# Hybrid state-space and attention block followed by routed mixture of experts

A Trainium2 kernel in Tile, and a series of changes to it. Each change is traced through the code, then its result is given.

The kernel streams weight blocks through `wp`: `dma` loads a `raw` tile, `split` makes a high part on `act` and a remainder on `vec`, and `pe` sums the products in `acc` tiles of `pacc`. Generators such as `init_stats`, `ssm`, `scan` and `attention` are advanced alongside these blocks and signal one another through flags in `prog`; their short matmuls and transposes use the two-slot tags "bga" and "bgb". Large SBUF tiles share the one-slot pools of `U`, so a later tile takes over the slot of an earlier one. In the second half the 32 experts run in groups of four through `gather`, `gate_up`, `down` and `scatter`, and a runtime loop handles experts that exceed `CAP`. Tile derives the semaphores from reads and writes of tiles, and a tile's slot passes on only when all accesses of the earlier tile are done.

## The inputs

The reference program's inputs, by name, type and shape:

~~~text
x: float32 [1, 256, 2048]
attn_norm_g: float32 [1, 2048]
w_in: float32 [1, 2048, 8192]
lambda_re: float32 [1, 64, 64]
lambda_im: float32 [1, 64, 64]
log_dt: float32 [1, 64]
ssm_b_re: float32 [1, 64, 64, 16]
ssm_b_im: float32 [1, 64, 64, 16]
ssm_c_re: float32 [1, 64, 16, 64]
ssm_c_im: float32 [1, 64, 16, 64]
ssm_d: float32 [1, 1024]
w_glu: float32 [1, 1024, 1024]
q_norm_g: float32 [1, 128]
k_norm_g: float32 [1, 128]
w_branch_ssm: float32 [1, 1024, 2048]
w_branch_att: float32 [1, 1024, 2048]
w_out: float32 [1, 2048, 2048]
ffn_norm_g: float32 [1, 2048]
router_group_w: float32 [1, 2048, 4]
router_group_b: float32 [1, 4]
router_expert_w: float32 [1, 2048, 32]
router_expert_b: float32 [1, 32]
expert_w_gate: float32 [1, 32, 2048, 512]
expert_w_up: float32 [1, 32, 2048, 512]
expert_w_down: float32 [1, 32, 512, 2048]
~~~

## The kernel

This version passes the check below. Parts that the changes do not touch are left out, as marked.

~~~python
import math
from contextlib import ExitStack
import concourse.bass as bass
import concourse.tile as tile
from concourse import mybir
from concourse._compat import with_exitstack
from concourse.masks import make_identity
F32 = mybir.dt.float32
F32R = mybir.dt.float32r
I32 = mybir.dt.int32
AF = mybir.ActivationFunctionType
OP = mybir.AluOpType
AX = mybir.AxisListType
PSUM = bass.MemoryType.PSUM
P = 128
T = 256
D = 2048
EPS = 1e-6
NE = 32
CAP = 32
BIG = 1.0e4
U_LATE = (2, 1)
SHORT = 0.1
D_MERGE = 1
D_X2 = 2
D_ROUTE = 3
LN1 = -2
LN2 = -1
EX1 = -2
U_TR = 3
W0 = 22
SIN_AT = 13
HOLD = 8
X2_AT = 24
TAILB = (24, 24, 0, 0)
LSPLIT = 512
NEG = -1.0e30
MAGIC = 12582912.0
WARM = (36, 8)
class Meter:
    def __init__(self, eng, load, key):
        self.eng, self.load, self.key = eng, load, key
    def __getattr__(self, name):
        f = getattr(self.eng, name)
        def call(out, *args, **kw):
# ... lines 46 to 48 left out
            if self.key == "vec":
                fast = name in ("tensor_scalar", "tensor_copy")
                size = n
                if name == "tensor_reduce":
                    size = 1
                    for d in args[0].shape[1:]:
                        size *= d
                t = 0.065 + size * (0.00055 if fast else 0.00105) + (SHORT if n <= 40 else 0.0)
            elif self.key == "act":
                t = 0.1 + n * 0.00085
            elif name == "transpose":
                t = 0.11
            elif args[1].dtype == F32R:
                t = max(n, 256) / 2400.0
            else:
                t = 4 * n / 2400.0 * (out.shape[0] / 128.0)
                if out.shape[0] == P and n <= 256:
                    t += 0.107
            self.load[self.key] += t
# ... lines 68 to 70 left out
def hybrid_block(ctx, tc, A, out):
# ... lines 72 to 77 left out
    U = {i: ctx.enter_context(tc.tile_pool(name=f"u{i}", bufs=1)) for i in range(11) if i != 6}
    def unit(i, shape, dt, name):
        return U[i].tile(shape, dt, name=name, tag="u")
    def slot(h, shape, dt, name):
        return hp.tile(shape, dt, name=name, tag=f"h{h}")
    cp = ctx.enter_context(tc.tile_pool(name="cp", bufs=1))
    wctx = ExitStack()
    cq = wctx.enter_context(tc.tile_pool(name="cq", bufs=1))
    wp = wctx.enter_context(tc.tile_pool(name="wp", bufs=3))
    hp = wctx.enter_context(tc.tile_pool(name="hp", bufs=1))
    pacc = ctx.enter_context(tc.tile_pool(name="pacc", bufs=4, space=PSUM))
    pbg = ctx.enter_context(tc.tile_pool(name="pbg", bufs=2, space=PSUM))
    ctx.enter_context(tc.manual_schedule())
    def acc_tile(name="acc"):
        return pacc.tile([P, 512], F32, name=name, tag="acc")
    def bg_tile(k):
        return pbg.tile([P, 512], F32, name="bg" + "ab"[k], tag="bg" + "ab"[k])
    blocks = []
    def add_block(src, nk, begin, mm, fin):
        blocks.append((src, nk, begin, mm, fin))
    subs = []
    raw_t, hl_t = {}, {}
    def dma(i):
        if i >= len(subs):
            return
        src, s = subs[i][:2]
        raw_t[i] = wp.tile([P, 2, 512], F32, name="raw", tag="raw")
        sp.dma_start(raw_t[i], src[:, 2 * s:2 * s + 2, :])
    def split(i):
        if i >= len(subs):
            return
        raw = raw_t.pop(i)
        h = wp.tile([P, 2, 512], F32R, name="wh", tag="wh")
        l = wp.tile([P, 2, 512], F32R, name="wl", tag="wl")
        act.copy(h, raw)
        vec.tensor_tensor(l, raw, h, op=OP.subtract)
        hl_t[i] = (h, l)
    xh = unit(0, [P, 16, T], F32R, "xh")
    xl = unit(1, [P, 16, T], F32R, "xl")
    xT = unit(4, [P, 16, T], F32, "xT")
    g1 = cq.tile([P, 16], F32, name="g1")
    small = cq.tile([P, 3, 32], F32, name="lamdt")
    cq.tile([P, 88], F32, name="level")
    dsk = cq.tile([P, 16], F32, name="dsk")
    qkg = cq.tile([P, 2], F32, name="qkg")
    g2 = cp.tile([P, 16], F32, name="g2")
    wrg = cq.tile([P, 16, 36], F32, name="wrg")
    rbias = cp.tile([P, 36], F32, name="rbias")
    ones = cp.tile([P, P], F32, name="ones")
    vec.memset(ones, 1.0)
    tiny = cq.tile([P, 1], F32, name="tiny")
    act.activation(tiny, ones[:, 0:1], AF.Copy)
    ident = cp.tile([P, P], F32, name="ident")
    make_identity(nc, ident)
    uge = cq.tile([P, P], F32, name="uge")
    pool.affine_select(out=uge, in_=ones, pattern=[[-1, P]], compare_op=OP.is_ge, fill=0.0,
                       base=0, channel_multiplier=1)
    ult = cp.tile([P, P], F32, name="ult")
    pool.affine_select(out=ult, in_=ones, pattern=[[1, P]], compare_op=OP.is_gt, fill=0.0,
                       base=0, channel_multiplier=-1)
    nmask = cq.tile([P, P], F32, name="nmask")
    pool.memset(nmask, 0.0)
    pool.affine_select(out=nmask, in_=nmask, pattern=[[1, P]], compare_op=OP.is_gt, fill=NEG,
                       base=0, channel_multiplier=-1)
    dmask = cq.tile([P, 32], F32, name="dmask")
    pool.memset(dmask, 0.0)
    for i in range(4):
        pool.affine_select(out=dmask, in_=dmask, pattern=[[-1, 32]], compare_op=OP.not_equal, fill=1.0,
                           base=-32 * i, channel_multiplier=1)
    iota = cp.tile([P, 32], F32, name="iota")
    pool.iota(iota, pattern=[[1, 32]], base=0, channel_multiplier=0, allow_small_or_imprecise_dtypes=True)
    eidx = cp.tile([P, 1], F32, name="eidx")
    pool.iota(eidx, pattern=[[1, 1]], base=0, channel_multiplier=1, allow_small_or_imprecise_dtypes=True)
    iotan = cp.tile([P, 32], F32, name="iotan")
    vec.tensor_scalar(iotan, iota, -BIG, None, op0=OP.add)
    desc = cp.tile([P, 8], F32, name="desc")
    vec.tensor_scalar(desc, iota[:, 0:8], -1.0, 8.0, op0=OP.mult, op1=OP.add)
    def rsqrt(y, v, t):
        act.activation(t, v, AF.Sqrt)
        vec.reciprocal(y, t)
        vec.tensor_tensor(t, y, y, op=OP.mult)
        vec.tensor_tensor(t, t, v, op=OP.mult)
        vec.tensor_scalar(t, t, -0.5, 1.5, op0=OP.mult, op1=OP.add)
        vec.tensor_tensor(y, y, t, op=OP.mult)
    rstd = cq.tile([P, 2], F32, name="rstd")
    rstdp = cq.tile([P, 2], F32, name="rstdp")
    uy = unit(2, [P, 2, 8, T], F32, "uy")
    uS, yT = uy[:, 0].rearrange("p a (b c) -> p (a b) c", b=2), uy[:, 1]
    uT = uy[:, 0]
    uP = yT.rearrange("p (g a) (b t h) -> p (g a b) t h", g=4, a=2, b=4, t=2)
    prog = {"step": 0}
    def b_orient(src, nk, lh, ll, fin, flag=None, par=False):
        st = {}
        def begin():
            if flag:
                need(flag)
            st["a"] = [acc_tile() for _ in range(2)]
        def mm(s, h, l):
            last = s == nk // 2 - 1
            for t01 in ((0,), (1,)) if last else ((0, 1),):
                for x, w in ((lh, h), (ll, h), (lh, l)):
                    for kk in range(2):
                        k = 2 * s + kk
                        for t in t01:
                            tt = slice(t, T, 2) if par else slice(t * P, t * P + P)
                            pe.matmul(st["a"][t], x(k)[:, tt], w[:, kk], start=(k == 0 and w is h and x is lh),
                                      stop=(k == nk - 1 and w is l))
        add_block(src, nk, begin, mm, lambda: fin(st["a"]))
    def a_orient(src, nk, rh, rl, fin, banks, flag=None):
        st = {}
        def begin():
            if flag:
                need(flag)
            st["a"] = banks()
        def mm(s, h, l):
            for x, w in ((rh, h), (rl, h), (rh, l)):
                for kk in range(2):
                    k = 2 * s + kk
                    for m in range(4):
                        pe.matmul(st["a"][m][:, 0:T], w[:, kk, m * P:m * P + P], x(k),
                                  start=(k == 0 and w is h and x is rh), stop=(k == nk - 1 and w is l))
        add_block(src, nk, begin, mm, lambda: fin(st["a"]))
    acc4 = lambda: [acc_tile() for _ in range(4)]
    def u_fin(n):
        return lambda a: later(U_LATE[n], lambda: u_out(n)(a))
    def u_out(n):
        def f(a):
            need("rstd")
            for t in range(2):
                act.activation(uP[:, 16 * n:16 * n + 16, t], a[t].rearrange("p (g h) -> p g h", h=32), AF.Copy,
                               scale=rstdp[:, t:t + 1])
            for c in range(2):
                later(U_TR + c, lambda c=c: u_tr(2 * n + c))
        return f
    def u_tr(c):
        ps = bg_tile(c % 2)
        for i in range(4):
            b = 4 * c + i
            pe.transpose(ps[:, P * i:P * i + P], uP[:, 2 * b:2 * b + 2].rearrange("p g t h -> p (g t h)"), ident)
        act.copy(uS[:, 4 * c:4 * c + 4], ps.rearrange("p (i c) -> p i c", i=4))
        if c == 3:
            prog["u"] = True
    for n in range(2):
        b_orient(A["win"][n], 16, lambda k: xh[:, k], lambda k: xl[:, k], u_fin(n), par=True)
    nu = len(blocks)
    S = {}
    def qkv_fin(which, half):
        def f(a):
            if which == 0 and half == 0:
                S["vq"] = unit(9, [P, 4, 1024], F32, "vq")
                S["qk"] = unit(3, [P, 2, 2, 1024], F32, "qk")
            if which == 2 and half == 0:
                S["v"] = S["vq"][:, 0:2]
            for t in range(2):
                dst = (S["v"][:, t] if which == 2 else S["qk"][:, which, t])[:, 512 * half:512 * half + 512]
                act.activation(dst, a[t], AF.Copy, scale=rstd[:, t:t + 1])
            prog[("qkv", which, half)] = True
        return f
    for which in range(3):
        for half in range(2):
            b_orient(A["win"][2 + 2 * which + half], 16, lambda k: xh[:, k], lambda k: xl[:, k], qkv_fin(which, half))
    def gate_fin(which, n):
        def f(a):
            if n == 0:
                need("qkT" if which == 1 else "att")
                S["gate", which] = unit(3 if which == 1 else 4, [P, 2, D], F32, f"gate{which}")
            for t in range(2):
                act.activation(S["gate", which][:, t, 512 * n:512 * n + 512], a[t], AF.Sigmoid,
                               scale=rstd[:, t:t + 1])
        return f
    for n in range(4):
        b_orient(A["win"][12 + n], 16, lambda k: xh[:, k], lambda k: xl[:, k], gate_fin(1, n))
    YA = {}
    def att_fin(n):
        def f(a):
            c = slice(512 * n, 512 * n + 512)
            for t in range(2):
                g = S["gate", 1][:, t, c]
                vec.tensor_tensor(g, a[t], g, op=OP.mult)
        return f
# ... lines 258 to 262 left out
        def f(a):
            if n == 0:
                ys = unit(7, [P, 2, 8, T], F32R, "ys")
                S["ys"] = (ys[:, 0], ys[:, 1])
            for m in range(4):
                b = 4 * n + m
                act.activation(uT[:, b], a[m][:, 0:T], AF.Sigmoid)
                vec.tensor_tensor(uT[:, b], uT[:, b], yT[:, b], op=OP.mult)
            for m in range(0, 4, 2):
                b = slice(4 * n + m, 4 * n + m + 2)
                act.copy(S["ys"][0][:, b], uT[:, b])
                vec.tensor_tensor(S["ys"][1][:, b], uT[:, b], S["ys"][0][:, b], op=OP.subtract)
# ... lines 275 to 278 left out
        def f(a):
            c = slice(512 * n, 512 * n + 512)
            if n == 0:
                S["m"] = [unit(j, [P, 2, 8, T], F32R, f"m{j}") for j in (1, 0)]
            for t in range(2):
                g = S["gate", 0][:, t, c]
                m = S["gate", 1][:, t, c]
                vec.tensor_tensor(g, a[t], g, op=OP.mult)
                vec.tensor_tensor(m, m, g, op=OP.add)
            for t in range(2):
                later(D_MERGE, lambda t=t: merge_tr(n, t))
        return f
    def merge_tr(n, t):
        ps = bg_tile(t)
        for i in range(4):
            k = 4 * n + i
            pe.transpose(ps[:, P * i:P * i + P], S["gate", 1][:, t, P * k:P * k + P], ident)
        tt = slice(P * t, P * t + P)
        pv = ps.rearrange("p (i c) -> p i c", i=4)
        ks = slice(4 * (n % 2), 4 * (n % 2) + 4)
        m = S["m"][n // 2]
        act.copy(m[:, 0, ks, tt], pv)
        vec.tensor_tensor(m[:, 1, ks, tt], pv, m[:, 0, ks, tt], op=OP.subtract)
    for n in range(4):
        b_orient(A["wbs"][n], 8, lambda k: S["ys"][0][:, k], lambda k: S["ys"][1][:, k], ssm_fin(n))
    ssq = cp.tile([P, 2, 4], F32, name="ssq")
    def out_fin(n):
        def f(a):
            c = slice(512 * n, 512 * n + 512)
            x2 = S["x2"]
            if n == 0:
                S["xt2"] = {}
                S["lg"] = [bg_tile(1), bg_tile(1)]
            for t in range(2):
                vec.tensor_tensor(x2[:, t, c], x2[:, t, c], a[t], op=OP.add)
            for t in range(2):
                later(D_X2 if n < 3 else 1, lambda t=t: x2_tr(n, t))
            for t in range(2):
                later(D_ROUTE if n < 3 else 2, lambda t=t: route_mm(n, t))
        return f
    def x2_tr(n, t):
        ps = bg_tile(0)
        for i in range(4):
            k = 4 * n + i
            pe.transpose(ps[:, P * i:P * i + P], S["x2"][:, t, P * k:P * k + P], ident)
        xt = S["xt2"][n, t] = slot((2 * n + t) % 4, [P, 4, P], F32, "xt2")
        act.copy(xt, ps.rearrange("p (i c) -> p i c", i=4))
        junk = slot(4 + (2 * n + t) % 4, [P, 512], F32, "junk")
        xs = S["x2"][:, t, 512 * n:512 * n + 512]
        if n < 3:
            act.activation(junk, xs, AF.Square, accum_out=ssq[:, t, n:n + 1])
            if n == 2 and t == 1:
                act.activation(tiny, ones[:, 0:1], AF.Sqrt)
        else:
            vec.scalar_tensor_tensor(junk, xs, 1.0, xs, op0=OP.mult, op1=OP.mult, accum_out=ssq[:, t, n:n + 1])
    def route_mm(n, t):
        for i in range(4):
            k = 4 * n + i
            pe.matmul(S["lg"][t][:, 0:36], S["xt2"][n, t][:, i], wrg[:, k], start=(k == 0), stop=(k == 15))
# ... lines 338 to 341 left out
    for b, s in turns:
        src, nk, begin, mm, fin = blocks[b]
        subs.append((src, s, nk, begin, mm, fin))
    def x_one(k):
        act.activation(xh[:, k], xT[:, k], AF.Copy, scale=g1[:, k:k + 1])
        vec.scalar_tensor_tensor(xl[:, k], xT[:, k], g1[:, k:k + 1], xh[:, k], op0=OP.mult, op1=OP.subtract)
    def x_prep(k0):
        for k in range(k0, k0 + 2):
            x_one(k)
    def x_load(k0, k1):
        sp.dma_start(xT[:, k0:k1], A["xT"][:, k0:k1])
    raw0 = wp.tile([P, 2, 512], F32, name="raw", tag="raw")
    src0 = subs[0][0]
    nc.scalar.dma_start(g1, A["g1"])
    for k in range(2):
        x_load(k, k + 1)
        sp.dma_start(raw0[:, k], src0[:, k])
    dma(1)
    x_load(2, 4)
    dma(2)
    x_load(4, 8)
    wps = acc_tile()
    for _ in range(W0):
        pe.transpose(wps[:, 0:P], ident, ident)
    hl_t[0] = tuple(wp.tile([P, 2, 512], F32R, name=n, tag=n) for n in ("wh", "wl"))
    for k in range(2):
        x_one(k)
        vec.tensor_copy(hl_t[0][0][:, k], raw0[:, k])
        vec.tensor_tensor(hl_t[0][1][:, k], raw0[:, k], hl_t[0][0][:, k], op=OP.subtract)
    dma(3)
    nc.scalar.dma_start(small, A["lamdt"])
    split(1)
    dma(4)
    x_prep(2)
    BC = unit(8, [P, 8, 32, 16], F32, "BC")
    def side_load(k):
        if k == 0:
            sp.dma_start(dsk, A["ssm_d"])
            sp.dma_start(qkg, A["qkg"])
            sp.dma_start(g2, A["g2"])
            sp.dma_start(rbias, A["rb"])
        elif k < 5:
            sp.dma_start(BC[:, k - 1], A["bc"][:, k - 1])
        else:
            sp.dma_start(wrg, A["wr"])
            prog["side"] = True
    rtmp = cq.tile([P, 3, 2, 2], F32, name="rtmp")
    xsq01 = slot(0, [P, 2, T], F32, "xsq01")
    xsq = [xsq01[:, 0], xsq01[:, 1], slot(1, [P, T], F32, "xsq2")]
    def init_stats():
        yield 0
        for at, j, red in ((4, 0, None), (6, 1, (0, 0, 8)), (9, 2, (1, 8, 12)), (12, 3, (2, 12, 16))):
            while prog["step"] < at:
                if prog["step"] == 2 and "sl" not in prog:
                    prog["sl"] = True
                    side_load(0)
                yield 0
# ... lines 399 to 405 left out
        side_load(5)
        ps = bg_tile(0)
        for o in range(2):
            for t in range(2):
                tt = slice(t, T, 2) if o else slice(P * t, P * t + P)
                for j in range(3):
                    pe.matmul(ps[:, 2 * o + t:2 * o + t + 1], xsq[j][:, tt], ones[:, 0:1], start=(j == 0), stop=(j == 2))
# ... lines 413 to 415 left out
        vec.tensor_copy(rstdp, rtmp[:, 0, 1])
        prog["rstd"] = True
        yield -1
        vec.tensor_tensor(wrg, wrg, g2[:, :, None].to_broadcast([P, 16, 36]), op=OP.mult)
        vec.tensor_scalar(qkg[:, 0:1], qkg[:, 0:1], float(P) ** -0.5, None, op0=OP.mult)
        yield 0.8
    coef = [cq.tile([P, 2, 2, 16], F32, name=f"coef{h}") for h in range(2)]
    prod = [cq.tile([P, 2, 2, 16], F32, name=f"prod{h}") for h in range(2)]
    def scan(Vs):
        at = [1, 1]
        while ("V", 0) not in prog:
            yield 0
        yield -1
        while min(at) < P:
            on = [h for h in range(2) if ("V", h) in prog and at[h] < P]
            for h in on:
                X, c = Vs[h], at[h]
                vec.tensor_tensor(prod[h], X[:, :, :, c - 1][:, :, None, :].to_broadcast([P, 2, 2, 16]), coef[h], op=OP.mult)
            for k in range(2):
                for h in on:
                    X, c = Vs[h], at[h]
                    vec.tensor_tensor(X[:, :, :, c], X[:, :, :, c], prod[h][:, k], op=OP.add)
            for h in on:
                at[h] += 1
            if len(on) == 1:
                load["vec"] += 0.4
            yield 1 if on else 0
        prog["scan"] = True
    def ssm():
        SE = pool
        sm_all = unit(7, [P, 128, 32], F32, "sm")
        sm = sm_all[:, 0:40]
        tw = [sm_all[:, 48 + 16 * i:64 + 16 * i].rearrange("p a b -> p (a b)").rearrange("p (a b) -> p a b", b=16) for i in range(5)]
        smi = cq.tile([P, 32], I32, name="smi")
        cnt = [0]
        def new():
            cnt[0] += 1
            return sm[:, cnt[0] - 1]
        def tt(o, a, b, op, eng=SE):
            eng.tensor_tensor(o, a, b, op=op)
            return o
        def axpy(o, x, c, y):
            w = new()
            SE.tensor_scalar(w, x, c, None, op0=OP.mult)
            tt(o, w, y, OP.add)
        def mul(a, b, o=None):
            return tt(new() if o is None else o, a, b, OP.mult)
        def dexp(x, out):
            xc, n, r, p = new(), new(), new(), new()
# ... lines 465 to 470 left out
            for c in (1.0 / 720, 1.0 / 120, 1.0 / 24, 1.0 / 6, 0.5, 1.0):
                SE.tensor_scalar(p, p, c, None, op0=OP.add)
                mul(p, r, p)
            SE.tensor_scalar(p, p, 1.0, None, op0=OP.add)
            SE.tensor_scalar(n, n, 127.0, 8388608.0, op0=OP.add, op1=OP.mult)
            SE.tensor_copy(smi, n)
            mul(p, smi.bitcast(F32), out)
            return out
        lr, li, ldt = small[:, 0], small[:, 1], small[:, 2]
        dt = dexp(ldt, new())
        mag = dexp(mul(lr, dt), new())
        th, n, r, sn, sh = mul(li, dt), new(), new(), new(), new()
        SE.tensor_scalar(n, th, 1.0 / (2 * math.pi), MAGIC, op0=OP.mult, op1=OP.add)
        SE.tensor_scalar(n, n, -MAGIC, None, op0=OP.add)
        axpy(r, n, -6.28125, th)
        axpy(r, n, -(2 * math.pi - 6.28125), r)
        SE.tensor_scalar(r, r, 3.1415925, -3.1415925, op0=OP.min, op1=OP.max)
        den, t, t2 = mul(lr, lr), mul(li, li), new()
        tt(den, den, t, OP.add)
        BBD = unit(9, [P, 2, 32, 2, 32], F32, "BBD")
        CBD = unit(5, [P, 4, 32, 32], F32, "CBD")
        pool.memset(BBD.rearrange("p a b t c -> p (a b t c)"), 0.0)
        pool.memset(CBD.rearrange("p a b c -> p (a b c)"), 0.0)
        yield 0
        while prog["step"] < SIN_AT:
# ... lines 496 to 498 left out
        vec.reciprocal(den, den)
        cs = mul(sh, sh)
        SE.tensor_scalar(cs, cs, -2.0, 1.0, op0=OP.mult, op1=OP.add)
        ar, ai = mul(mag, cs), mul(mag, sn)
        nr = new()
        SE.tensor_scalar(nr, ar, -1.0, None, op0=OP.add)
        cr, ci = mul(nr, lr), mul(ai, lr)
        tt(cr, cr, mul(ai, li, t), OP.add)
        tt(ci, ci, mul(nr, li, t2), OP.subtract)
        mul(cr, den, cr)
        mul(ci, den, ci)
        a2r, a2i = mul(ar, ar), mul(ar, ai)
        tt(a2r, a2r, mul(ai, ai, t), OP.subtract)
        SE.tensor_scalar(a2i, a2i, 2.0, None, op0=OP.mult)
        for h in range(2):
            hs = slice(16 * h, 16 * h + 16)
            SE.tensor_copy(coef[h][:, 0, 0], a2r[:, hs])
            SE.tensor_copy(coef[h][:, 0, 1], a2i[:, hs])
            SE.tensor_scalar(coef[h][:, 1, 0], a2i[:, hs], -1.0, None, op0=OP.mult)
            SE.tensor_copy(coef[h][:, 1, 1], a2r[:, hs])
        while prog["step"] < SIN_AT + 3:
            yield 0
        def bc(a):
            return a[:, :, None].to_broadcast([P, 32, 16])
        bre, bim, t1, t2 = (BC[:, 4 + i] for i in range(4))
        def diag(X, s, g):
            if X is BBD:
                return X[64 * g:64 * g + 64, s % 2, :, 1 - s // 2, 16 * g:16 * g + 16]
            return X[64 * g:64 * g + 64, s, :, 16 * g:16 * g + 16]
        def part(a, g):
            return a[64 * g:64 * g + 64]
        while "side" not in prog:
            yield 0
        Br, Bi, Cr, Ci = (BC[:, i] for i in range(4))
        tt(tw[0], Bi, bc(ci), OP.mult)
        tt(tw[1], Br, bc(ci), OP.mult)
        yield 0
        tt(t1, Br, bc(cr), OP.mult, vec)
        tt(bre, t1, tw[0], OP.subtract, vec)
        tt(tw[2], Ci, bc(ai), OP.mult)
        yield 0
        tt(t2, Bi, bc(cr), OP.mult, vec)
        tt(bim, t2, tw[1], OP.add, vec)
        tt(tw[3], Ci, bc(ar), OP.mult)
        yield 0
        tt(tw[0], bim, bc(ai), OP.mult)
        tt(tw[1], bre, bc(ai), OP.mult)
        tt(t1, Cr, bc(ar), OP.mult, vec)
        for g in range(2):
            act.copy(diag(BBD, 0, g), part(bre, g))
            tt(diag(CBD, 2, g), part(t1, g), part(tw[2], g), OP.subtract, vec)
        yield 0
        tt(t2, Cr, bc(ai), OP.mult, vec)
        for g in range(2):
            act.copy(diag(BBD, 1, g), part(bim, g))
            vec.scalar_tensor_tensor(diag(CBD, 3, g), part(t2, g), -1.0, part(tw[3], g), op0=OP.mult, op1=OP.subtract)
        yield 0
        tt(t1, bre, bc(ar), OP.mult, vec)
        for g in range(2):
            tt(diag(BBD, 2, g), part(t1, g), part(tw[0], g), OP.subtract, vec)
            act.copy(diag(CBD, 0, g), part(Cr, g))
        yield 0
        tt(t2, bim, bc(ar), OP.mult, vec)
        for g in range(2):
            tt(diag(BBD, 3, g), part(t2, g), part(tw[1], g), OP.add, vec)
            act.mul(diag(CBD, 1, g), part(Ci, g), -1.0)
        yield 0
        BT = unit(4, [P, 16, 2, P], F32, "BT")
        for b in range(0, 16, 2):
            ps = bg_tile(b // 2 % 2)
            for i in range(2):
                for s in range(2):
                    pe.transpose(ps[:, T * i + P * s:T * i + P * s + P],
                                 BBD[:, s, 2 * (b + i):2 * (b + i) + 2].rearrange("p a t c -> p (a t c)"), ident)
            act.copy(BT[:, b:b + 2], ps.rearrange("p (i s c) -> p i s c", i=2, s=2))
            yield 0.7
        CB = cq.tile([P, 16, 32], F32, name="CB")
        vec.tensor_tensor(CB, dmask[:, None, :].to_broadcast([P, 16, 32]), dsk[:, :, None].to_broadcast([P, 16, 32]),
                          op=OP.mult)
        ps = bg_tile(1)
        for b in range(16):
            for i in range(2):
                for s in range(2):
                    pe.matmul(ps[64 * i:64 * i + 32, 32 * b:32 * b + 32], BBD[:, s, 2 * b + i, 1], CBD[:, s, 2 * b + i],
                              start=(s == 0), stop=(s == 1), tile_position=(0, 64 * i))
            if b % 8 == 7:
                yield 1.0
        for i in range(2):
            r = slice(64 * i, 64 * i + 32)
            vec.tensor_tensor(CB[r], CB[r], ps[r].rearrange("p (b c) -> p b c", b=16), op=OP.add)
        while "u" not in prog:
            yield 0
        yield 0
        Vs = [unit(7 + h, [P, 2, 16, P], F32, f"Vs{h}") for h in range(2)]
        gens.append(scan(Vs))
        gens.append(gelu())
        for b in range(8):
            tiles = [bg_tile(0), bg_tile(1)]
            for ri in range(2):
                for i in range(2):
                    r = slice(64 * i, 64 * i + 64)
                    for a in range(2):
                        pe.matmul(tiles[i][:, T * a + P * ri:T * a + P * ri + P], BT[r, 2 * b + a, ri], uS[r, 2 * b + a],
                                  start=True, stop=True, tile_position=(64 * i, 0))
            for i in range(2):
                src = tiles[i].rearrange("p (a r c) -> p r a c", a=2, r=2)
# ... lines 605 to 612 left out
        for b in range(8):
            pp = [bg_tile(0), bg_tile(0)]
            X = Vs[b // 4]
# ... lines 616 to 664 left out
    hst = cq.tile([P, 3, 2, 2, 8], F32, name="hst")
    def attention():
# ... lines 667 to 686 left out
        QT = [slot(h, [P, 2, T], F32, f"qkT{h}") for h in range(8)]
# ... lines 688 to 698 left out
        AT = unit(4, [P, 2, 2, 2, 3, P], F32, "AT")
# ... lines 700 to 756 left out
    def load_piece():
        n = nextp[0]
        if n >= len(pieces):
            return
        j = n % 11 if n < 22 else (n - 22) % 10
        j += n >= 22 and j > 5
        if used[0] <= held.get(j, -1):
            return
        held[j] = n
        e, i = pieces[n]
        tl = ring[j].tile([P, 4, 1024], F32, name="ew", tag="u")
        src = A["wgu"][e][:, 4 * i:4 * i + 4] if i < 4 else A["wd"][e][:, 4 * i - 16:4 * i - 12]
        if n < 7:
            for k in range(4):
                ahead.append(lambda k=k: sp.dma_start(tl[:, k], src[:, k]))
        else:
            for c0, cw in (((0, 1024),) if n < len(pieces) - 1 else ((0, LSPLIT), (LSPLIT, 1024 - LSPLIT))):
                sp.dma_start(tl[:, :, c0:c0 + cw], src[:, :, c0:c0 + cw])
        ptile[e, i] = tl
        nextp[0] += 1
# ... lines 777 to 779 left out
    def later(d, f):
        pend.append((prog["step"] + d, f))
    def run_pend():
        k = 0
        while k < len(pend):
            if pend[k][0] <= prog["step"]:
                pend.pop(k)[1]()
            else:
                k += 1
    def need(flag):
        while flag not in prog:
            assert gens
            for g in list(gens):
                if next(g, None) is None:
                    gens.remove(g)
    SLACK = 1.0
    CREDIT = 1.0
    BURST = 1.0
# ... lines 798 to 848 left out
    rt = ctx.enter_context(tc.tile_pool(name="rt", bufs=1, reuse_waits="tile"))
    for i in range(3):
        ring.append(ctx.enter_context(tc.tile_pool(name=f"w{i}", bufs=1, reuse_waits="tile")))
    def keep_busy(n):
        ps = acc_tile()
        for _ in range(n):
            pe.transpose(ps[:, 0:P], ident, ident)
    keep_busy(WARM[0])
    r2 = cp.tile([P, 4, 2], F32, name="r2")
# ... lines 858 to 861 left out
    lg = rt.tile([P, 2, 36], F32, name="lgs")
    for t in range(2):
        vec.scalar_tensor_tensor(lg[:, t], S["lg"][t][:, 0:36], rs2[:, t:t + 1], rbias, op0=OP.mult, op1=OP.add)
    R1 = rt.tile([P, 2, 2], F32, name="R1")
    R4 = rt.tile([P, 9, 2, 4], F32, name="R4")
    R32 = rt.tile([P, 6, 2, 4, 8], F32, name="R32")
    OV = rt.tile([32, 35], F32, name="OV")
    oli = rt.tile([1, 33], I32, name="oli")
# ... lines 870 to 903 left out
    M = R32[:, 3].rearrange("p t g e -> p t (g e)")
# ... lines 905 to 913 left out
    G = R32[:, 2].rearrange("p t g e -> p t (g e)")
    Go = R32[:, 5].rearrange("p t g e -> p t (g e)")
    def gates():
        vec.tensor_scalar(w1, dif, 1.0, None, op0=OP.add)
        vec.tensor_tensor(w1, w1, gsum[:, :, None].to_broadcast([P, 2, 4]), op=OP.mult)
        vec.reciprocal(w1, w1)
        vec.tensor_tensor(w2_, w1, dif, op=OP.mult)
        vec.tensor_tensor(oh1, oh1, w1[:, :, :, None].to_broadcast([P, 2, 4, 8]), op=OP.mult)
        vec.tensor_tensor(oh2, oh2, w2_[:, :, :, None].to_broadcast([P, 2, 4, 8]), op=OP.mult)
        vec.tensor_tensor(R32[:, 2], oh1, oh2, op=OP.add)
        vec.scalar_tensor_tensor(Go, rank, float(CAP), G, op0=OP.is_ge, op1=OP.mult)
    def overflow():
        ps = bg_tile(1)
        for t in range(2):
            pe.matmul(ps[0:32, 0:1], M[:, t], ones[:, 0:1], start=(t == 0), stop=(t == 1))
        vec.tensor_scalar(OV[:, 0:1], ps[0:32, 0:1], float(CAP), None, op0=OP.is_gt)
        vec.tensor_tensor(OV[:, 33:34], OV[:, 0:1], eidx[0:32], op=OP.mult)
        pe.matmul(ps[0:32, 1:2], ult[0:32, 0:32], OV[:, 0:1], start=True, stop=True)
        vec.tensor_copy(OV[:, 34:35], ps[0:32, 1:2])
        vec.tensor_scalar(OV[:, 1:33], iota[0:32], OV[:, 34:35], OV[:, 33:34], op0=OP.is_equal, op1=OP.mult)
        pe.matmul(ps[0:1, 2:35], ones[0:32, 0:1], OV[:, 0:33], start=True, stop=True)
        vec.tensor_copy(oli, ps[0:1, 2:35])
    XY = unit(0, [P, 2, 16, P], F32, "XY")
    XB = XY[:, 0]
    Y4 = XY[:, 1].rearrange("p a b -> p (a b)")
    SC = [None, None]
    def gather(q):
        EQ = rt.tile([P, 2, 4, 32], F32, name="EQ")
        SL = rt.tile([P, 2, P], F32, name="SL")
        es = slice(4 * q, 4 * q + 4)
        EQf = EQ.rearrange("p t e c -> p t (e c)")
        def select(e0, e1):
            n = e1 - e0
            vec.tensor_tensor(EQ[:, :, e0:e1], slotv[:, :, 4 * q + e0:4 * q + e1][:, :, :, None].to_broadcast([P, 2, n, 32]),
                              iotan[:, None, None, :].to_broadcast([P, 2, n, 32]), op=OP.is_equal)
            cs = slice(32 * e0, 32 * e1)
            for t in range(2):
                vec.tensor_scalar(SL[:, t, cs], EQf[:, t, cs], rs2[:, t:t + 1], None, op0=OP.mult)
        def fetch(k0, n):
            ps = bg_tile(0)
            for i in range(n):
                for t in range(2):
                    pe.matmul(ps[:, P * i:P * i + P], x2[:, t, P * (k0 + i):P * (k0 + i) + P], SL[:, t],
                              start=(t == 0), stop=(t == 1))
            vec.tensor_tensor(XB[:, k0:k0 + n], ps[:, 0:P * n].rearrange("p (i c) -> p i c", i=n),
                              g2[:, k0:k0 + n, None].to_broadcast([P, n, P]), op=OP.mult)
        select(0, 4)
        for k0 in range(0, 16, 4):
            for d in range(0, 4, 2 if q == 0 and k0 == 0 else 4):
                fetch(k0 + d, 2 if q == 0 and k0 == 0 else 4)
            yield
        if q == 0:
            gates()
        vec.tensor_tensor(EQ, EQ, G[:, :, es][:, :, :, None].to_broadcast([P, 2, 4, 32]), op=OP.mult)
        ps = bg_tile(1)
        for t in range(2):
            pe.transpose(ps[:, P * t:P * t + P], EQf[:, t], ident)
        sc = rt.tile([P, T], F32, name="sc", tag=f"sc{q % 2}")
        act.copy(sc, ps[:, 0:T])
        SC[q % 2] = sc
        if q == 0:
            overflow()
    def gate_up(e, gen):
        q, i = divmod(e, 4)
        gu = acc_tile()
        for k4 in range(4):
            next(gen, None)
            if k4 == (1 if e == 0 else 0):
                next(gen, None)
            if e >= NE - 2:
                keep_busy(24)
            w = ptile[e, k4]
            for kk in range(4):
                k = 4 * k4 + kk
                for j in range(4):
                    pe.matmul(gu[32 * j:32 * j + 32, 0:T], XB[:, k, 32 * i:32 * i + 32], w[:, kk, T * j:T * j + T],
                              start=(k == 0), stop=(k == 15), tile_position=(0, 32 * j))
            used[0] += 1
            load_piece()
        for _ in gen:
            pass
        sg = rt.tile([P, P], F32, name="sg", tag=f"sg{e % 2}")
        act.activation(sg, gu[:, 0:P], AF.Silu)
        vec.tensor_tensor(sg, sg, gu[:, P:T], op=OP.mult)
        ht = bg_tile(1)
        pe.transpose(ht[:, 0:P], sg, ident)
        hT = rt.tile([P, P], F32, name="hT", tag=f"hT{e % 2}")
        act.copy(hT, ht[:, 0:P])
        return hT
    def down(e, hT, dn, c0, cw):
        i = e % 4
        w = ptile[e, 4 + c0 // 1024]
        n4 = cw // 4
        for j in range(4):
            for c in range(4):
                x0 = c0 % 1024 + n4 * c
                pe.matmul(dn[32 * c:32 * c + 32, c0 // 4:c0 // 4 + n4], hT[:, 32 * j:32 * j + 32],
                          w[:, j, x0:x0 + n4], start=(j == 0), stop=(j == 3), tile_position=(0, 32 * c))
        if (c0 + cw) % 1024 == 0:
            used[0] += 1
            load_piece()
        for c in range(4):
            act.copy(Y4[32 * i:32 * i + 32, c0 + n4 * c:c0 + n4 * c + n4], dn[32 * c:32 * c + 32, c0 // 4:c0 // 4 + n4])
    def scatter(q, n, ts=(0, 1)):
        if q == 0 and n == 0:
            S["acc"] = unit(3, [P, 2, D], F32, "accv")
        accv = S["acc"]
        c = slice(512 * n, 512 * n + 512)
        for t in ts:
            ps = acc_tile()
            pe.matmul(ps, SC[q % 2][:, P * t:P * t + P], Y4[:, c], start=True, stop=True)
            vec.tensor_tensor(accv[:, t, c], (x2 if q == 0 else accv)[:, t, c], ps, op=OP.add)
            if q == NE // 4 - 1:
                sp.dma_start(out[t][:, c], accv[:, t, c])
    while nextp[0] < 11:
        load_piece()
    for e in range(NE - 2):
        hT = gate_up(e, gather(e // 4) if e % 4 == 0 else iter(()))
        dn = acc_tile()
        for c0 in (0, 1024):
            down(e, hT, dn, c0, 1024)
            if e % 4 == 3:
                for n in range(c0 // 512, c0 // 512 + 2):
                    scatter(e // 4, n)
    pair = [(e, gate_up(e, iter(())), acc_tile()) for e in (NE - 2, NE - 1)]
    q = NE // 4 - 1
    keep_busy(TAILB[0])
    down(*pair[0], 0, 1024)
    keep_busy(TAILB[1])
    down(*pair[1], 0, 1024)
    scatter(q, 0)
    scatter(q, 1)
    keep_busy(TAILB[2])
    down(*pair[0], 1024, 1024)
    keep_busy(TAILB[3])
    down(*pair[1], 1024, LSPLIT)
    scatter(q, 2, (0,))
    down(*pair[1], 1024 + LSPLIT, 1024 - LSPLIT)
    scatter(q, 2, (1,))
    scatter(q, 3)
    accv = S["acc"]
    XO = unit(2, [P, 16, T], F32, "XO")
    WO = [unit(u, [P, 4, 1024], F32, f"WO{u}") for u in (4, 9, 7, 0)]
    hO = unit(8, [P, 2, 512], F32, "hO")
    hOT = unit(1, [P, 4, T], F32, "hOT")
    novr = nc.values_load(oli[0:1, 0:1], min_val=0, max_val=15)
    with tc.For_i(0, novr) as it:
        er = nc.values_load(oli[0:1, bass.ds(it + 1, 1)], min_val=0, max_val=NE - 1)
        gp = [acc_tile() for _ in range(4)]
        for k4 in range(4):
            sp.dma_start(WO[k4], A["wgu"][bass.ds(er, 1), :, 4 * k4:4 * k4 + 4, :].rearrange("a p k c -> p (a k) c"))
            for t in range(2):
                ps = bg_tile(0)
                for i in range(4):
                    k = 4 * k4 + i
                    pe.transpose(ps[:, P * i:P * i + P], x2[:, t, P * k:P * k + P], ident)
                vec.tensor_tensor(XO[:, 4 * k4:4 * k4 + 4, P * t:P * t + P], ps.rearrange("p (i c) -> p i c", i=4),
                                  g2[:, 4 * k4:4 * k4 + 4, None].to_broadcast([P, 4, P]), op=OP.mult)
# ... lines 1072 to 1077 left out
        for t in range(2):
            for hf in range(2):
# ... lines 1080 to 1082 left out
                vec.scalar_tensor_tensor(h4, g4[:, :, 1], rs2[:, t:t + 1], h4, op0=OP.mult, op1=OP.mult)
            ps = bg_tile(1)
            for j in range(4):
                pe.transpose(ps[:, P * j:P * j + P], hO[:, t, P * j:P * j + P], ident)
            vec.tensor_copy(hOT[:, :, P * t:P * t + P], ps.rearrange("p (j c) -> p j c", j=4))
        for j2 in range(2):
            sp.dma_start(WO[j2], A["wd"][bass.ds(er, 1), :, 4 * j2:4 * j2 + 4, :].rearrange("a p k c -> p (a k) c"))
        for t in range(2):
            for n in range(4):
                ps = acc_tile()
                for j in range(4):
                    pe.matmul(ps, hOT[:, j, P * t:P * t + P], WO[n // 2][:, j, 512 * (n % 2):512 * (n % 2) + 512],
# ... lines 1095 to 1099 left out
def _layout(inputs):
# ... lines 1101 to 1103 left out
    def tiles(w):
        k, n = w.shape
        return c(w.reshape(k // P, P, n // 512, 512).transpose(2, 1, 0, 3))
    def pair(a):
        return a.reshape(32, 2, 64, -1).transpose(1, 2, 0, 3).reshape(P, 32, -1)
    x = g["x"].reshape(T, D)
# ... lines 1110 to 1132 left out
def kernel(**inputs):
    import concourse.bacc as _bacc
    import concourse.tile as _tile
    from concourse.bass_utils import run_bass_kernel_spmd as _run
    arrays = _layout(inputs)
    nc = _bacc.Bacc("TRN2", target_bir_lowering=False, num_devices=1, dynamic_dma_scratch_size=1024)
    aps = {n: nc.dram_tensor(n, a.shape, mybir.dt.from_np(a.dtype), kind="ExternalInput").ap() for n, a in arrays.items()}
    out = nc.dram_tensor("out", (2, P, D), F32, kind="ExternalOutput").ap()
    with _tile.TileContext(nc) as tc:
        hybrid_block(tc, aps, out)
    r = _run(nc, [arrays], core_ids=[0])
    return r.results[0]["out"].reshape(1, T, D)
~~~

## The check

Each version is built for the chip and then run in the instruction-level simulator with its race detector on. The run must end, and the outputs must be finite and agree with the reference within bounds. A version can fail by a data race (a PSUM bank conflict among them), a semaphore race, a deadlock, NaN or inf, wrong values, a read of memory that it has not written, or a refusal by the build. The simulator fills memory that was never written with NaN and refuses most reads of bytes that still belong to an earlier tile. Tile gives a tile its slot at its first write; tiles of one tag take their slots in the order in which the code first writes them, while other ready work may be reordered; a deadlock over slots is found when the kernel is built.

## Change 1, to the kernel above

~~~diff
--- before.py
+++ after.py
@@ -214,7 +214,7 @@
         for i in range(4):
             b = 4 * c + i
             pe.transpose(ps[:, P * i:P * i + P], uP[:, 2 * b:2 * b + 2].rearrange("p g t h -> p (g t h)"), ident)
-        act.copy(uS[:, 4 * c:4 * c + 4], ps.rearrange("p (i c) -> p i c", i=4))
+        vec.tensor_copy(uS[:, 4 * c:4 * c + 4], ps.rearrange("p (i c) -> p i c", i=4))
         if c == 3:
             prog["u"] = True
     for n in range(2):
@@ -353,25 +353,27 @@
     raw0 = wp.tile([P, 2, 512], F32, name="raw", tag="raw")
     src0 = subs[0][0]
     nc.scalar.dma_start(g1, A["g1"])
-    for k in range(2):
-        x_load(k, k + 1)
-        sp.dma_start(raw0[:, k], src0[:, k])
+    x_load(0, 1)
+    nc.scalar.dma_start(raw0[:, 0], src0[:, 0])
+    x_load(1, 2)
+    nc.scalar.dma_start(raw0[:, 1], src0[:, 1])
     dma(1)
     x_load(2, 4)
     dma(2)
-    x_load(4, 8)
+    dma(3)
+    x_load(4, 6)
     wps = acc_tile()
     for _ in range(W0):
         pe.transpose(wps[:, 0:P], ident, ident)
+    nc.scalar.dma_start(small, A["lamdt"])
     hl_t[0] = tuple(wp.tile([P, 2, 512], F32R, name=n, tag=n) for n in ("wh", "wl"))
     for k in range(2):
         x_one(k)
         vec.tensor_copy(hl_t[0][0][:, k], raw0[:, k])
         vec.tensor_tensor(hl_t[0][1][:, k], raw0[:, k], hl_t[0][0][:, k], op=OP.subtract)
-    dma(3)
-    nc.scalar.dma_start(small, A["lamdt"])
     split(1)
     dma(4)
+    x_load(6, 8)
     x_prep(2)
     BC = unit(8, [P, 8, 32, 16], F32, "BC")
     def side_load(k):
@@ -443,9 +445,7 @@
         prog["scan"] = True
     def ssm():
         SE = pool
-        sm_all = unit(7, [P, 128, 32], F32, "sm")
-        sm = sm_all[:, 0:40]
-        tw = [sm_all[:, 48 + 16 * i:64 + 16 * i].rearrange("p a b -> p (a b)").rearrange("p (a b) -> p a b", b=16) for i in range(5)]
+        sm = unit(7, [P, 40, 32], F32, "sm")
         smi = cq.tile([P, 32], I32, name="smi")
         cnt = [0]
         def new():
@@ -530,38 +530,36 @@
         while "side" not in prog:
             yield 0
         Br, Bi, Cr, Ci = (BC[:, i] for i in range(4))
-        tt(tw[0], Bi, bc(ci), OP.mult)
-        tt(tw[1], Br, bc(ci), OP.mult)
-        yield 0
         tt(t1, Br, bc(cr), OP.mult, vec)
-        tt(bre, t1, tw[0], OP.subtract, vec)
-        tt(tw[2], Ci, bc(ai), OP.mult)
-        yield 0
-        tt(t2, Bi, bc(cr), OP.mult, vec)
-        tt(bim, t2, tw[1], OP.add, vec)
-        tt(tw[3], Ci, bc(ar), OP.mult)
-        yield 0
-        tt(tw[0], bim, bc(ai), OP.mult)
-        tt(tw[1], bre, bc(ai), OP.mult)
-        tt(t1, Cr, bc(ar), OP.mult, vec)
+        tt(t2, Bi, bc(ci), OP.mult, vec)
+        tt(bre, t1, t2, OP.subtract, vec)
+        yield 1.8
+        tt(t1, Bi, bc(cr), OP.mult, vec)
+        tt(t2, Br, bc(ci), OP.mult, vec)
+        tt(bim, t1, t2, OP.add, vec)
         for g in range(2):
             act.copy(diag(BBD, 0, g), part(bre, g))
-            tt(diag(CBD, 2, g), part(t1, g), part(tw[2], g), OP.subtract, vec)
-        yield 0
-        tt(t2, Cr, bc(ai), OP.mult, vec)
+            act.copy(diag(BBD, 1, g), part(bim, g))
+        yield 1.8
+        for (s, x0, x1, op) in ((2, bre, bim, OP.subtract), (3, bim, bre, OP.add)):
+            tt(t1, x0, bc(ar), OP.mult, vec)
+            tt(t2, x1, bc(ai), OP.mult, vec)
+            for g in range(2):
+                tt(diag(BBD, s, g), part(t1, g), part(t2, g), op, vec)
+            yield 2.4
         for g in range(2):
-            act.copy(diag(BBD, 1, g), part(bim, g))
-            vec.scalar_tensor_tensor(diag(CBD, 3, g), part(t2, g), -1.0, part(tw[3], g), op0=OP.mult, op1=OP.subtract)
-        yield 0
-        tt(t1, bre, bc(ar), OP.mult, vec)
+            act.copy(diag(CBD, 0, g), part(Cr, g))
+            act.mul(diag(CBD, 1, g), part(Ci, g), -1.0)
+        tt(t1, Cr, bc(ar), OP.mult, vec)
+        tt(t2, Ci, bc(ai), OP.mult, vec)
         for g in range(2):
-            tt(diag(BBD, 2, g), part(t1, g), part(tw[0], g), OP.subtract, vec)
-            act.copy(diag(CBD, 0, g), part(Cr, g))
-        yield 0
-        tt(t2, bim, bc(ar), OP.mult, vec)
+            tt(diag(CBD, 2, g), part(t1, g), part(t2, g), OP.subtract, vec)
+        yield 2.4
+        tt(t1, Cr, bc(ai), OP.mult, vec)
+        tt(t2, Ci, bc(ar), OP.mult, vec)
         for g in range(2):
-            tt(diag(BBD, 3, g), part(t2, g), part(tw[1], g), OP.add, vec)
-            act.mul(diag(CBD, 1, g), part(Ci, g), -1.0)
+            vec.scalar_tensor_tensor(diag(CBD, 3, g), part(t1, g), -1.0, part(t2, g), op0=OP.mult, op1=OP.subtract)
+        yield 2.4
         yield 0
         BT = unit(4, [P, 16, 2, P], F32, "BT")
         for b in range(0, 16, 2):
~~~

The change moves the `uS` copy to `vec`, reorders the opening DMAs over two queues, shrinks `sm`, and builds the `BBD` and `CBD` blocks without `tw`. Two things are to be checked: whether the earlier `dma(3)` can get its `raw` slot without `raw0`'s readers depending on anything queued behind it, and whether every product in `t1` and `t2` is consumed before it is overwritten.

`wp` has bufs=3, so `raw0`, `dma(1)` and `dma(2)` fill tag "raw", and `dma(3)` waits for the four `vec` instructions that read `raw0`. Behind `dma(3)` on `sp` stand `x_load(4, 6)`, `dma(4)` and `x_load(6, 8)`. The readers need both halves of `raw0` and `g1`, which go over `nc.scalar`. On `vec` they follow `x_one(0)` and `x_one(1)`, which need `x_load(0, 1)` and `x_load(1, 2)`, both ahead of `dma(3)`. Nothing queued behind `dma(3)` feeds them, so the slot comes free. `dma(4)` takes the slot of the tile that `split(1)`, written before it, reads.

`t1` and `t2` are `BC[:, 6]` and `BC[:, 7]`, and only `vec` writes and reads them. Six pairs of products are formed: for `bre`, `bim`, `diag(BBD, 2, g)`, `diag(BBD, 3, g)`, `diag(CBD, 2, g)` and `diag(CBD, 3, g)`. Each pair's consumer, for both values of `g` in the last four, stands before the next write of `t1`, and every yield follows a consumer. `act` reads only `bre`, `bim`, `Cr` and `Ci`, which are not rewritten here. The signs also agree with the removed lines.

Verdict: it passes the check.

Result: the version passed the check.

## Change 2, to the kernel above

~~~diff
--- before.py
+++ after.py
@@ -1000,7 +1000,7 @@
         hT = rt.tile([P, P], F32, name="hT", tag=f"hT{e % 2}")
         act.copy(hT, ht[:, 0:P])
         return hT
-    def down(e, hT, dn, c0, cw):
+    def down(e, hT, dn, c0, cw, copy=True):
         i = e % 4
         w = ptile[e, 4 + c0 // 1024]
         n4 = cw // 4
@@ -1012,7 +1012,7 @@
         if (c0 + cw) % 1024 == 0:
             used[0] += 1
             load_piece()
-        for c in range(4):
+        for c in range(4) if copy else ():
             act.copy(Y4[32 * i:32 * i + 32, c0 + n4 * c:c0 + n4 * c + n4], dn[32 * c:32 * c + 32, c0 // 4:c0 // 4 + n4])
     def scatter(q, n, ts=(0, 1)):
         if q == 0 and n == 0:
@@ -1037,6 +1037,9 @@
                     scatter(e // 4, n)
     pair = [(e, gate_up(e, iter(())), acc_tile()) for e in (NE - 2, NE - 1)]
     q = NE // 4 - 1
+    SCr = rt.tile([P, T], F32, name="SCr")
+    for c in range(4):
+        act.copy(SCr[32 * c:32 * c + 32], SC[q % 2][96:128])
     keep_busy(TAILB[0])
     down(*pair[0], 0, 1024)
     keep_busy(TAILB[1])
@@ -1045,12 +1048,35 @@
     scatter(q, 1)
     keep_busy(TAILB[2])
     down(*pair[0], 1024, 1024)
-    keep_busy(TAILB[3])
-    down(*pair[1], 1024, LSPLIT)
-    scatter(q, 2, (0,))
-    down(*pair[1], 1024 + LSPLIT, 1024 - LSPLIT)
-    scatter(q, 2, (1,))
-    scatter(q, 3)
+    accv = S["acc"]
+    ends = {}
+    for n in (2, 3):
+        c = slice(512 * n, 512 * n + 512)
+        for t in range(2):
+            ps = ends[n, t] = acc_tile() if n == 2 else bg_tile(t)
+            if n == 3 and t == 1:
+                pe.matmul(ps, ident, accv[:, t, c], start=True, stop=False)
+            pe.matmul(ps, SC[q % 2][0:96, P * t:P * t + P], Y4[0:96, c], start=not (n == 3 and t == 1), stop=False)
+    for n in (2, 3):
+        c = slice(512 * n, 512 * n + 512)
+        e, hT, dn = pair[1]
+        if n == 3:
+            dn = acc_tile()
+        down(e, hT, dn, 512 * n, 512, copy=False)
+        yl = rt.tile([P, P], F32, name="yl", tag=f"sg{n % 2}")
+        act.copy(yl, dn[:, P * n:P * n + P])
+        for t in range(2):
+            ps = ends[n, t]
+            for g in range(4):
+                r = slice(32 * g, 32 * g + 32)
+                pe.matmul(ps[:, P * g:P * g + P], SCr[r, P * t:P * t + P], yl[r], start=False, stop=True,
+                          tile_position=(32 * g, 0))
+            if n == 3 and t == 1:
+                act.copy(accv[:, t, c], ps)
+                nc.scalar.dma_start(out[t][:, c], accv[:, t, c])
+            else:
+                vec.tensor_tensor(accv[:, t, c], accv[:, t, c], ps, op=OP.add)
+                sp.dma_start(out[t][:, c], accv[:, t, c])
     accv = S["acc"]
     XO = unit(2, [P, 16, T], F32, "XO")
     WO = [unit(u, [P, 4, 1024], F32, f"WO{u}") for u in (4, 9, 7, 0)]
~~~

The change replaces the last two column blocks' scatter by sums opened early over `Y4[0:96]` and finished with 32-row matmuls of the last expert from `SCr` and `yl`. Two things are to be checked: whether the matmuls at row positions `32 * g` may share the bank of `ends[n, t]`, and whether the four `acc` slots cover all tiles open at once.

`ends[n, t]` is a [P, 512] F32 tile: 2 KiB per partition, one whole PSUM bank. For each `g`, `pe` multiplies `SCr[r, P * t:P * t + P]` by `yl[r]` with `tile_position=(32 * g, 0)`. The four matmuls read rows 0-31, 32-63, 64-95 and 96-127, so they are four row tiles, and each writes all 128 partitions of that one bank, 128 columns apiece. They stand back to back on `pe`. The first waits for the `act.copy` into `yl`; the second then needs nothing further, and its columns are disjoint.

The Trainium skill's page "TensorE: Matmul & The Clock Gate" has matmuls of distinct row groups running concurrently. Its page "PSUM — Partial Sum Buffer" says that different row tiles may not write one bank quadrant together, and that four or more fp32 columns raise an error on the chip. At `n` = 2, `t` = 0, `g` = 0 and `g` = 1 meet this way in `ends[2, 0]`, with no wait between.

The `acc` count is sound: `pair[1]`'s `dn` and two `ends` tiles are three of four, and the new `dn` comes after their reads. The unordered bank writes are a data race.

Verdict: it fails with a data race.

Result: the version failed with a data race.

~~~text
PsumBankConflict: PSUM bank conflict (core 0): PE WRITE(acc_10886) and the earlier PE WRITE(acc_10886) both use PSUM bank 0, partitions 0-31, and nothing orders them: the earlier instruction is PE instruction #6814 and engine PE is only synchronized with PE instructions through #6813. PSUM collision: two Tensor Engine matmuls from different row tiles (stationary operands at SBUF partitions 0 and 32, tiling mode 32x128) write the same PSUM bank quadrant (partitions 0-127 and 0-127) without ordering. The PE array runs different row tiles of one tiling mode concurrently; on trn2 this is NRT error 1004 (PSUM_COLLISION) at 4 or more fp32 columns per matmul and silently wrong sums at 1-2 columns. Order the two with a semaphore wait, or put them on different banks. (neuron-cc's scheduler fences such pairs, in a pass concourse does not run; Tile serializes the accesses to each PSUM bank.)
[cut]
~~~

## Change 3, to the kernel above

~~~diff
--- before.py
+++ after.py
@@ -1000,7 +1000,7 @@
         hT = rt.tile([P, P], F32, name="hT", tag=f"hT{e % 2}")
         act.copy(hT, ht[:, 0:P])
         return hT
-    def down(e, hT, dn, c0, cw):
+    def down(e, hT, dn, c0, cw, copy=True):
         i = e % 4
         w = ptile[e, 4 + c0 // 1024]
         n4 = cw // 4
@@ -1012,7 +1012,7 @@
         if (c0 + cw) % 1024 == 0:
             used[0] += 1
             load_piece()
-        for c in range(4):
+        for c in range(4) if copy else ():
             act.copy(Y4[32 * i:32 * i + 32, c0 + n4 * c:c0 + n4 * c + n4], dn[32 * c:32 * c + 32, c0 // 4:c0 // 4 + n4])
     def scatter(q, n, ts=(0, 1)):
         if q == 0 and n == 0:
@@ -1037,6 +1037,10 @@
                     scatter(e // 4, n)
     pair = [(e, gate_up(e, iter(())), acc_tile()) for e in (NE - 2, NE - 1)]
     q = NE // 4 - 1
+    SCr = rt.tile([P, 4, T], F32, name="SCr")
+    pool.memset(SCr, 0.0)
+    for c in range(4):
+        act.copy(SCr[32 * c:32 * c + 32, c], SC[q % 2][96:128])
     keep_busy(TAILB[0])
     down(*pair[0], 0, 1024)
     keep_busy(TAILB[1])
@@ -1045,12 +1049,33 @@
     scatter(q, 1)
     keep_busy(TAILB[2])
     down(*pair[0], 1024, 1024)
-    keep_busy(TAILB[3])
-    down(*pair[1], 1024, LSPLIT)
-    scatter(q, 2, (0,))
-    down(*pair[1], 1024 + LSPLIT, 1024 - LSPLIT)
-    scatter(q, 2, (1,))
-    scatter(q, 3)
+    accv = S["acc"]
+    ends = {}
+    for n in (2, 3):
+        c = slice(512 * n, 512 * n + 512)
+        for t in range(2):
+            ps = ends[n, t] = acc_tile() if n == 2 else bg_tile(t)
+            if n == 3 and t == 1:
+                pe.matmul(ps, ident, accv[:, t, c], start=True, stop=False)
+            pe.matmul(ps, SC[q % 2][0:96, P * t:P * t + P], Y4[0:96, c], start=not (n == 3 and t == 1), stop=False)
+    for n in (2, 3):
+        c = slice(512 * n, 512 * n + 512)
+        e, hT, dn = pair[1]
+        if n == 3:
+            dn = acc_tile()
+        down(e, hT, dn, 512 * n, 512, copy=False)
+        yl = rt.tile([P, P], F32, name="yl", tag=f"sg{n % 2}")
+        act.copy(yl, dn[:, P * n:P * n + P])
+        for t in range(2):
+            ps = ends[n, t]
+            for g in range(4):
+                pe.matmul(ps[:, P * g:P * g + P], SCr[:, g, P * t:P * t + P], yl, start=False, stop=(g == 3))
+            if n == 3 and t == 1:
+                act.copy(accv[:, t, c], ps)
+                nc.scalar.dma_start(out[t][:, c], accv[:, t, c])
+            else:
+                vec.tensor_tensor(accv[:, t, c], accv[:, t, c], ps, op=OP.add)
+                sp.dma_start(out[t][:, c], accv[:, t, c])
     accv = S["acc"]
     XO = unit(2, [P, 16, T], F32, "XO")
     WO = [unit(u, [P, 4, 1024], F32, f"WO{u}") for u in (4, 9, 7, 0)]
~~~

The change replaces the last two column blocks' scatter by sums opened early over `Y4[0:96]` and finished with full-height matmuls of `yl` against a zero-padded `SCr`. Two things are to be checked: whether each `SCr[:, g]` is zero outside its 32 copied rows when `pe` reads it, and whether the `start=False` matmuls add to exactly the columns that `ends[n, t]` already holds.

`pool.memset(SCr, 0.0)` writes all of [P, 4, T], and the four `act.copy` calls written after it fill `SCr[32 * c:32 * c + 32, c]`. Tile orders the overlapping writes, and `pe` reads `SCr[:, g, ...]` after both. For each `g`, rows `32 * g` to `32 * g + 31` hold the last expert's 32 rows and the other 96 rows are zero. `yl` is written on all 128 partitions from `dn`, whose four 32-partition strips `down` has filled. The zero rows therefore meet finite numbers, and only strip `g` contributes. All four matmuls have the full 128 rows, so no separate row tiles meet in the bank.

Each `ends[n, t]` fills one bank. Its first matmul has `start=True` over all 512 columns: `SC[q % 2][0:96, ...]` by `Y4[0:96, c]`, or `ident` by `accv` for (3, 1). The Trainium skill's page "PSUM — Partial Sum Buffer" says that such a write sets the bits and that later writes without the flag add. The `start=(j == 0)` matmuls of `down` go to `dn`, another bank. The four closing matmuls cover columns 0-127, 128-255, 256-383 and 384-511 once each, so every column gets its missing term.

Verdict: it passes the check.

Result: the version passed the check.
